# A change to a kernel

A Trainium2 kernel in raw Bass. Each change is traced through the code before it is run; then its result is given, and at the end why.

## The inputs

From the reference program:

~~~python
D_MODEL = 1024
BATCH = 1
SEQ = 1024
DEPTH = 1
CHUNK = 64
EPS = 1e-6
ATTN_HEADS = 16
ATTN_KV_HEADS = 4
Q_PER_KV = ATTN_HEADS // ATTN_KV_HEADS
HEAD_DIM = 64
ATTN_WIDTH = ATTN_HEADS * HEAD_DIM
KV_WIDTH = ATTN_KV_HEADS * HEAD_DIM
WINDOW = 128
WINDOW_CHUNKS = (WINDOW + CHUNK - 1) // CHUNK
BAND = WINDOW_CHUNKS * CHUNK
ROPE_THETA = 10000.0
SSD_EXPAND = 2
SSD_WIDTH = SSD_EXPAND * D_MODEL
SSD_HEAD_DIM = 64
SSD_HEADS = SSD_WIDTH // SSD_HEAD_DIM
SSD_GROUPS = 4
HEADS_PER_GROUP = SSD_HEADS // SSD_GROUPS
SSD_STATE = 128
CONV_WIDTH = 4
CONV_CHANNELS = SSD_WIDTH + 2 * SSD_GROUPS * SSD_STATE
IN_SIZES = (ATTN_WIDTH, KV_WIDTH, KV_WIDTH, ATTN_WIDTH, SSD_WIDTH, CONV_CHANNELS, SSD_HEADS, 2 * D_MODEL)
IN_WIDTH = 2 * ATTN_WIDTH + 2 * KV_WIDTH + SSD_WIDTH + CONV_CHANNELS + SSD_HEADS + 2 * D_MODEL
kernel_name = "hybrid_swa_sink_ssd_gated_merge"
_drawn_inputs = setup_inputs
def setup_inputs(seed: int = 0) -> dict:
    key = jax.random.key(seed)
    ks = jax.random.split(key, 20)
    f32 = jnp.float32
    x = jax.random.normal(ks[0], (BATCH, SEQ, D_MODEL), f32)
    norm_gain = 1.0 + 0.02 * jax.random.normal(ks[1], (DEPTH, D_MODEL), f32)
    w_in = jax.random.normal(ks[2], (DEPTH, D_MODEL, IN_WIDTH), f32) * D_MODEL ** -0.5
    b_gate = 0.02 * jax.random.normal(ks[3], (DEPTH, 2 * D_MODEL), f32)
    q_norm_gain = 1.0 + 0.02 * jax.random.normal(ks[4], (DEPTH, HEAD_DIM), f32)
    k_norm_gain = 1.0 + 0.02 * jax.random.normal(ks[5], (DEPTH, HEAD_DIM), f32)
    attn_sinks = 0.5 * jax.random.normal(ks[6], (DEPTH, ATTN_HEADS), f32)
    w_attn_proj = jax.random.normal(ks[7], (DEPTH, ATTN_WIDTH, D_MODEL), f32) * ATTN_WIDTH ** -0.5
    conv_w = jax.random.normal(ks[8], (DEPTH, CONV_WIDTH, CONV_CHANNELS), f32) * CONV_WIDTH ** -0.5
    conv_b = 0.02 * jax.random.normal(ks[9], (DEPTH, CONV_CHANNELS), f32)
    dt0 = jnp.exp(jax.random.uniform(ks[10], (DEPTH, SSD_HEADS), f32, np.log(1e-3), np.log(1e-1)))
    dt_bias = dt0 + jnp.log(-jnp.expm1(-dt0))
    a_log = jnp.log(jax.random.uniform(ks[11], (DEPTH, SSD_HEADS), f32, 1.0, 16.0))
    d_skip = 1.0 + 0.1 * jax.random.normal(ks[12], (DEPTH, SSD_HEADS), f32)
    ssd_norm_gain = 1.0 + 0.02 * jax.random.normal(ks[13], (DEPTH, SSD_WIDTH), f32)
    w_ssd_proj = jax.random.normal(ks[14], (DEPTH, SSD_WIDTH, D_MODEL), f32) * SSD_WIDTH ** -0.5
    w_out = jax.random.normal(ks[15], (DEPTH, D_MODEL, D_MODEL), f32) * D_MODEL ** -0.5
    return {"x": x, "norm_gain": norm_gain, "w_in": w_in, "b_gate": b_gate,
            "q_norm_gain": q_norm_gain, "k_norm_gain": k_norm_gain, "attn_sinks": attn_sinks,
            "w_attn_proj": w_attn_proj, "conv_w": conv_w, "conv_b": conv_b, "dt_bias": dt_bias,
            "a_log": a_log, "d_skip": d_skip, "ssd_norm_gain": ssd_norm_gain,
            "w_ssd_proj": w_ssd_proj, "w_out": w_out}
def setup_inputs(seed=0):
    import zlib
    import numpy as np
    out = dict(_drawn_inputs(seed))
    spreads = {}
    factors = {'norm_gain': 3.531,
     'b_gate': 8.0,
     'q_norm_gain': 8.0,
     'k_norm_gain': 8.0,
     'attn_sinks': 8.0,
     'conv_b': 14.408,
     'ssd_norm_gain': 29.4,
     'd_skip': 8.0}
    for name, (base, spread) in spreads.items():
        noise = np.random.default_rng([zlib.crc32(name.encode()), seed]).standard_normal(out[name].shape)
        drawn = base * np.exp(spread * noise) if base else spread * noise
        out[name] = __import__('jax').numpy.asarray(drawn.astype(out[name].dtype))
    for name, factor in factors.items():
        out[name] = (out[name] * factor).astype(out[name].dtype)
    return out
~~~

## The kernel

This version passes the check below. Parts that the changes do not touch are left out, as marked.

~~~python
import concourse.bass as bass
from concourse import mybir
from contextlib import ExitStack
import numpy as np
P = 128
T = 1024
DM = 1024
NT = T // P
NK = DM // P
HALF = T // 2
CH = 64
HD = 64
NH = 16
NKV = 4
GROUPS = 4
HG = 8
NHS = GROUPS * HG
V0, K0, Q0, X0U, Z0 = 1, 3, 5, 13, 37
PLAIN, UNITS = 45, 109
B2, B3 = 0, 32
# ... lines 21 to 37 left out
class Chain:
    def __init__(self, eng, sem):
        self.eng, self.sem, self.n = eng, sem, 0
    def link(self, ins):
        ins.then_inc(self.sem, 1)
        self.n = self.n + 1
        self.eng.wait_ge(self.sem, self.n)
    def loop(self, eng_loop, count, steps):
        base = self.n
        with eng_loop(0, count) as i:
            self.n = i * steps + base
# ... lines 49 to 54 stand in the diff
    ALU, ACT, AX = mybir.AluOpType, mybir.ActivationFunctionType, mybir.AxisListType
    ds = bass.ds
# ... lines 57 to 71 left out
    with root:
        def sbuf(name, shape, dt=f32):
            return root.enter_context(nc.sbuf_tensor("sb_" + name, shape, dt))
        def sems(*names):
            return [root.enter_context(nc.semaphore(n)) for n in names]
        cst = sbuf("cst", [P, BLOCK1_CONSTS])
        const_tiles = [(0, cst)]
        def C(name, lo=0, hi=None):
            b, e = CONST_AT[name]
            first, tile = const_tiles[b >= BLOCK1_CONSTS]
# ... lines 82 to 96 left out
        X0 = sbuf("X0", [P, 2, NK, T], f32r)
# ... lines 98 to 101 left out
        X1 = sbuf("X1", [P, 2, NK, T], f32r)
# ... lines 103 to 109 left out
        acc_all = acc[:, :, :].rearrange("p k t -> p (k t)")
        part_all = part[:, :, :].rearrange("p s t -> p (s t)")
        res_all = res[:, :, :].rearrange("p s t -> p (s t)")
        def carve(region, at, *shape):
            end = at + int(np.prod(shape))
            view = region[:, at:end]
            if len(shape) == 2:
                view = view.rearrange("p (a b) -> p a b", b=shape[1])
            elif len(shape) == 3:
                view = view.rearrange("p (a b c) -> p a b c", b=shape[1], c=shape[2])
            return view, end
        def flat(ap):
            return ap.rearrange("p a b -> p (a b)")
# ... lines 123 to 143 left out
        w_in = sems("w_in0", "w_in1")
        w_hi, w_lo, unit_done = sems("w_hi", "w_lo", "unit_done")
        p_hi, p_lo, prod = sems("p_hi", "p_lo", "prod")
        def load_w(sp, u, c, at):
            if u >= 2:
                sp.wait_ge(w_hi, at * c + (u - 1))
                sp.wait_ge(w_lo, at * c + (u - 1))
            src = a["w_units"][ds(at * c + (PLAIN + u), 1)] if c else a["w_units"][PLAIN + u:PLAIN + u + 1]
            sp.dma_start(raw_unit(u % 2), src.rearrange("a p c -> (a p) c")).then_inc(w_in[u % 2], 16)
# ... lines 153 to 189 left out
        (consts_in, block1_in, gain_in, rope_in, v_in1, v_hi, v_lo, dt_lo, x_sq, x_rt, xn_ready, xt_done, x_hi, x_lo,
         t_done, t_hi, t_lo, t_lo2, b12_copied, p1_copied, vd_done, v_copied, z_taken, dve_step) = sems(
            "consts_in", "block1_in", "gain_in", "rope_in", "v_in1", "v_hi", "v_lo", "dt_lo", "x_sq", "x_rt", "xn_ready", "xt_done", "x_hi", "x_lo",
            "t_done", "t_hi", "t_lo", "t_lo2", "b12_copied", "p1_copied", "vd_done", "v_copied", "z_taken", "dve_step")
        dt_dve, dt_act, dt_pe, csT_ready, cs_stored, pads_set, pads_in, sel_ready = sems(
# ... lines 195 to 198 left out
        (sum_done, u2_done, u3_done, c22_done, c21_done, c12_done, c11_taken) = sems(
            "sum_done", "u2_done", "u3_done", "c22_done", "c21_done", "c12_done", "c11_taken")
        (squared, act_a, act_b, swap_a, swap_b, dve_a, dve_b, k_rt, k_norm, ssq_done, ssq_copied,
         qst_rt, silu_done, b12_moved) = sems(
            "squared", "act_a", "act_b", "swap_a", "swap_b", "dve_a", "dve_b", "k_rt", "k_norm", "ssq_done", "ssq_copied",
            "qst_rt", "silu_done", "b12_moved")
        z_stored = sems("z_stored0", "z_stored1")
        v_stored = sems("v_stored0", "v_stored1")
        raw_in = sems("raw_in0", "raw_in1")
        x_in = sems("x_in0", "x_in1", "x_in23", "x_in45", "x_in67")
        stored = sems("stored0", "stored1")
# ... lines 210 to 245 left out
        def _(sp):
# ... lines 247 to 255 left out
            sp.dma_start(dtraw[:], a["w_units"][0].rearrange("p (k c) -> p k c", k=NK)[:, :, 0:NHS]).then_inc(v_in1, 16)
# ... lines 257 to 299 left out
        def _(pool):
# ... lines 301 to 306 left out
            def v_low(n, hi, lo, src):
                pool.wait_ge(v_hi, n + 1)
                nc.gpsimd.tensor_tensor(lo, src, hi.bitcast(f32), ALU.subtract).then_inc(v_lo, 1)
# ... lines 310 to 320 left out
            def product_low(n, idx):
                pool.wait_ge(p_hi, 7 * n + idx + 1)
                nc.gpsimd.tensor_tensor(ring(idx, 1), operand(n, order(n)[idx]), ring(idx, 0).bitcast(f32), ALU.subtract).then_inc(p_lo, 1)
            for q in range(4):
# ... lines 325 to 328 left out
                nc.gpsimd.tensor_tensor(t_block(1, q, 0, n), ttmp[q % 2][:, 0:n], t_block(0, q, 0, n).bitcast(f32), ALU.subtract).then_inc(t_lo, 1)
# ... lines 330 to 335 left out
        def _(act):
# ... lines 337 to 341 left out
            def x_high(n):
                act.wait_ge(xt_done, n + 1)
                nc.scalar.activation(x_block(0, n), x_banks(n).rearrange("p b (k t) -> p b k t", t=P), ACT.Copy).then_inc(x_hi, 1)
            def b12_copy(q):
# ... lines 346 to 349 left out
                nc.scalar.activation(ttmp[q % 2][:, 3].rearrange("p k t -> p (k t)"), x_banks(2 * q + 1)[:, 0, :], ACT.Copy).then_inc(b12_copied, 1)
            def t_high(q):
                act.wait_ge(t_done, q + 1)
                nc.scalar.activation(t_block(0, q), ttmp[q % 2][:], ACT.Copy).then_inc(t_hi, 1)
            def v_copy(n):
# ... lines 355 to 358 left out
                nc.scalar.activation(vst[:, n % 2, :], F[:, n % 2, 0:2 * P], ACT.Copy).then_inc(v_copied, 1)
                act.wait_ge(v_copied, n + 1)
                act.dma_start(v_d[CH + i * P:CH + (i + 1) * P, :], vst[:, n % 2, :]).then_inc(v_stored[n % 2], 16)
            def split(n, idx):
# ... lines 363 to 371 left out
                nc.scalar.activation(ring(idx, 0), operand(n, order(n)[idx]), ACT.Copy).then_inc(p_hi, 1)
# ... lines 373 to 381 left out
            def v_high(u):
                act.wait_ge(v_in1, 32)
                nc.scalar.activation(vw[:, 0, :, u * P:(u + 1) * P], raw_unit(u).rearrange("p (k c) -> p k c", k=NK),
                                     ACT.Copy).then_inc(v_hi, 1)
            for n in range(NT):
# ... lines 387 to 389 left out
                if n == 1:
                    v_high(1)
                    nc.scalar.activation(vw[:, 0, :, 2 * P:VD], dtraw[:], ACT.Copy).then_inc(v_hi, 1)
# ... lines 393 to 410 left out
            def free_raw_a(n):
# ... lines 412 to 416 left out
                else:
                    act.wait_ge(z_stored[0], 16 * (m + 1))
            def p1_copy(n):
# ... lines 420 to 425 left out
                nc.scalar.activation(u2[:], F[:, 0, :], ACT.Copy).then_inc(p1_copied, 1)
            def c11(n):
# ... lines 428 to 440 left out
                elif kind == "x":
                    nc.scalar.activation(raw[:, 0, 0:HALF], F[:, 0, :], ACT.Copy).then_inc(c11_taken, 1)
# ... lines 443 to 465 left out
            def post_a(n):
                kind, m = kinds[n], before_pair(kinds[n], n)
                act.wait_ge(c12_done, n + 1)
                if kind in ("k", "q"):
                    count = (m if kind == "k" else m + 1) * 2 + 2
# ... lines 471 to 496 left out
            for n in range(NPAIR):
# ... lines 498 to 523 left out
                if n == 2:
                    act.wait_ge(dt_pe, KSS_DONE)
                    act.wait_ge(dve_a, 1)
                    for u in range(2):
                        nc.scalar.activation(krms[:, u, :], flat(M[:, 2 * u:2 * u + 2, :]), ACT.Sqrt, bias=eps[:], scale=1.0 / HD).then_inc(k_rt, 1)
# ... lines 529 to 531 left out
                if n == 1:
                    act.wait_ge(dt_pe, CST_DONE)
                    nc.scalar.activation(csT[:, :], M[0:NHS, 2:4, :].rearrange("p b c -> p (b c)"), ACT.Copy).then_inc(csT_ready, 1)
                    act.wait_ge(csT_ready, 1)
                    act.dma_start(cs_d[:, :], csT[:, :]).then_inc(cs_stored, 16)
                if n == 7:
                    act.wait_ge(ssq_done, 8)
                    nc.scalar.activation(ssq_sb[:], M[:, 0, :], ACT.Copy).then_inc(ssq_copied, 1)
# ... lines 540 to 555 left out
        def _(dve):
            ch = Chain(dve, dve_step)
            ch.link(nc.vector.memset(eps[:], EPS))
            def x_low(n):
# ... lines 560 to 562 left out
                nc.vector.tensor_tensor(x_block(1, n), x_banks(n).rearrange("p b (k t) -> p b k t", t=P),
                                        x_block(0, n).bitcast(f32), ALU.subtract).then_inc(x_lo, 1)
            def combine_x(q):
# ... lines 566 to 572 left out
                nc.vector.tensor_tensor(tmp(1), A[:, 1, :], tmp(2), ALU.subtract).then_inc(t_done, 1)
# ... lines 574 to 576 left out
            def sums123(n):
# ... lines 578 to 583 left out
                nc.vector.tensor_tensor(sums[:, 1, :], sums[:, 0, :], raw_w(n, 0, 0), ALU.subtract).then_inc(sum_done, 1)
            def sum4(n):
                dve.wait_ge(p_lo, 7 * n + 2)
                dve.wait_ge(sum_done, 3 * n + 2)
                nc.vector.tensor_tensor(sums[:, 1, :], raw_w(n, 0, 1), sums[:, 1, :], ALU.subtract).then_inc(sum_done, 1)
            dve.wait_ge(gain_in, 16)
            for n in range(NT):
# ... lines 591 to 594 left out
                if n == 2:
                    dve.wait_ge(v_hi, 3)
                    nc.vector.tensor_tensor(vw[:, 1, :, 2 * P:VD], dtraw[:], vw[:, 0, :, 2 * P:VD].bitcast(f32),
                                            ALU.subtract).then_inc(dt_lo, 1)
# ... lines 599 to 612 left out
            nc.vector.tensor_tensor(t_block(1, 3, 2, 4), ttmp[1][:, 2:4], t_block(0, 3, 2, 4).bitcast(f32), ALU.subtract).then_inc(t_lo2, 1)
# ... lines 614 to 619 left out
            def free_raw_b(n):
                if n and kinds[n - 1] == "z":
                    dve.wait_ge(z_stored[1], 16 * (before_pair("z", n - 1) + 1))
# ... lines 623 to 634 left out
            def take_c12(n):
                dve.wait_ge(prod, 7 * n + 7)
                if n and kinds[n - 1] == "z":
                    dve.wait_ge(z_stored[0], 16 * (before_pair("z", n - 1) + 1))
                nc.vector.tensor_tensor(raw[:, 0, HALF:T], u2[:], F[:, 3, :], ALU.add).then_inc(c12_done, 1)
            def rope_first(u, count, k, n):
# ... lines 641 to 647 left out
                else:
                    dve.wait_ge(stored[u], 16 * (count - 1))
                nc.vector.tensor_tensor(res[:, u, :], raw[:, u, :], cos[:], ALU.mult)
            def rope_rest(u, count, k):
                dve.wait_ge((swap_a, swap_b)[u], 64 * count)
                if not k:
                    dve.wait_ge((dve_b, dve_a)[u], count - u)
                to = gqs[:, u, :] if k else conv_acc(1)
                ch.link(nc.vector.tensor_tensor(to, gqs[:, u, :], sin[:], ALU.mult))
                nc.vector.tensor_tensor(res[:, u, :], res[:, u, :], to, ALU.subtract).then_inc((dve_a, dve_b)[u], 1)
            def tap(unit, k):
                return C("conv_w")[:, 4 * unit + k:4 * unit + k + 1]
            def conv(m, u, back, n):
# ... lines 661 to 663 left out
                ins = nc.vector.scalar_tensor_tensor(to[:, back:], raw[:, u, 0:T - back], tap(2 * m + u, 3 - back), to[:, back:], ALU.mult, ALU.add)
# ... lines 665 to 678 left out
            dve.sem_inc(dt_dve, 1)
# ... lines 680 to 695 left out
            nc.vector.tensor_tensor(d0, dt_sb, neg_a[:].unsqueeze(1).to_broadcast([P, NT, NHS]), ALU.mult).then_inc(dt_dve, 1)
            for n in range(1, NPAIR):
# ... lines 698 to 711 left out
                elif kind in ("k", "q"):
                    k = kind == "k"
                    count = 1 if k else m + 2
                    take_c12(n - 1)
                    if k:
# ... lines 717 to 720 left out
                        nc.vector.tensor_tensor(t5, d0, cs_sb, ALU.subtract).then_inc(dt_dve, 1)
# ... lines 722 to 756 left out
        def _(pe):
# ... lines 758 to 810 left out
            def square_sums(i):
                pe.wait_ge(squared, 2 * (i + 2))
                pe.wait_ge(c11_taken, i + 4)
                for s in range(2):
                    n = 2 * i + s
                    first = 28 - (8 * (n // 4) + n % 4)
# ... lines 817 to 821 left out
            for n in range(8):
# ... lines 823 to 836 left out
                if n == 0:
# ... lines 838 to 840 left out
                    nc.tensor.matmul(M[:, 1, 0:NT * NHS], C("ones"), dA, start=True, stop=True).then_inc(dt_pe, 1)
# ... lines 842 to 870 left out
        assert w <= (NK - 1) * T
        pT, w = carve(X1_low, (NK - 1) * T, 2, 4, P)
        pT_heads = pT.rearrange("p n (a u) m -> p n u a m", u=2)
        ytmp, _ = carve(X1_low, (NK - 1) * T, 2, 512)
        dec, w = carve(X1_high, 0, 2, HG, P)
        xdt, w = carve(X1_high, w, GROUPS, 512)
        xdd, w = carve(X1_high, w, GROUPS, 512)
# ... lines 878 to 886 stand in the diff
        y_off = (O[:, 1, :], Tb[:, 1, :])
        (sc_done, xr_done, pt_done, pv_done, brt_done, cb_done, yd_done, yg_done, st_done) = sems(
            "sc_done", "xr_done", "pt_done", "pv_done", "brt_done", "cb_done", "yd_done", "yg_done", "st_done")
        (step2, negm_ready, sinkm_ready, norm_ready, xdt_ready, cbm_ready, wT_ready, y_taken,
         state_ready, yout_ready, ncs_ready, seg_ready) = sems(
            "step2", "negm_ready", "sinkm_ready", "norm_ready", "xdt_ready", "cbm_ready", "wT_ready",
            "y_taken", "state_ready", "yout_ready", "ncs_ready", "seg_ready")
        (probs_ready, sinke_ready, pT_ready, brow_ready, oT_ready, dec_ready, half_taken) = sems(
            "probs_ready", "sinke_ready", "pT_ready", "brow_ready", "oT_ready", "dec_ready", "half_taken")
# ... lines 896 to 901 stand in the diff
                                (y_taken, 1), (yout_ready, 1), (oT_ready, 2), (o_stored, 16), (y_stored, 16)):
                sp.sem_inc(sem, credit)
# ... lines 904 to 910 left out
            def load_bc(j, at_j):
                sp.wait_ge(yg_done, j * 4 + 1)
                sp.dma_start(bc[:], x_d[16:24, :, ds(at_j, P)].rearrange("n p t -> p n t")).then_inc(bc_in, 16)
            def tile_loads(j, at_j, first):
# ... lines 915 to 923 left out
                if first:
                    sp.wait_ge(prod, 7 * (NPAIR - 1) + 5)
# ... lines 926 to 938 stand in the diff
                    sp.dma_start(ecsb[HD * h:HD * h + HD],
                                 ecs_d.rearrange("(n u) t -> u n t", u=2)[h, :, ds(at_j, P)].partition_broadcast(HD)).then_inc(ecs_in, 16)
                for n in range(3, 6):
                    load_w(sp, B2 + n, 4, j)
            tile_loads(0, 0, True)
            with nc.sync.Fori(1, NT) as j:
                tile_loads(j, sp.snap(j * P), False)
        @block.tensor
        def _(pe):
            pe.wait_ge(c11_taken, NPAIR)
# ... lines 949 to 955 stand in the diff
                    to = (S, O)[r0 // 2]
# ... lines 957 to 963 left out
                def transpose4(bank, src, done):
                    for c in range(4):
                        last = nc.tensor.transpose(bank[:, c * P:(c + 1) * P], src(c), C("ident"))
                    last.then_inc(done, 1)
# ... lines 968 to 979 left out
                        last.then_inc(pv_done, 1)
# ... lines 981 to 987 stand in the diff
                def diag(g):
# ... lines 989 to 994 left out
                def off(g):
# ... lines 996 to 998 left out
                    last.then_inc(yg_done, 1)
                def new_state(g):
                    pe.wait_ge(xdd_ready, at(4, g + 1))
                    nc.tensor.matmul(S[:, g % 2, :], brow[:, g, :], xdd[:, g, :], start=True, stop=True).then_inc(st_done, 1)
# ... lines 1003 to 1011 left out
                pe.wait_ge(state_ready, at(4, 1))
# ... lines 1013 to 1042 left out
                diag(0)
                diag(1)
# ... lines 1045 to 1054 stand in the diff
                diag(2)
# ... lines 1056 to 1064 stand in the diff
            ch = Chain(dve, step2)
# ... lines 1066 to 1072 stand in the diff
                    return ap[:, ds(j, 1), lo:lo + n].rearrange("p a h -> p (a h)").unsqueeze(2).to_broadcast([P, n, width])
                def maxima(r):
                    bank = (S, O)[r // 2][:, r % 2, :].rearrange("p (c m) -> p c m", c=4)
                    ch.link(nc.vector.tensor_scalar(bank[0:CH, :, 0:CH], bank[0:CH, :, 0:CH],
                                                    C("pad_mask")[0:CH, ds(j, 1)], None, ALU.add))
                    h4 = slice(4 * r, 4 * r + 4)
                    ch.link(nc.vector.tensor_reduce(stat[:, 0, h4], bank, AX.X, ALU.max))
                    ch.link(nc.vector.scalar_tensor_tensor(stat[:, 1, h4], stat[:, 0, h4], -1.0,
# ... lines 1081 to 1110 left out
                def y_take(g):
                    to = flat(yo[:, 4 * g:4 * g + 4, :])
                    nc.vector.tensor_tensor(to, to, y_diag[g % 2], ALU.add)
                    nc.vector.tensor_tensor(ytmp[:, g % 2, :], y_off[g % 2], flat(ecsb[:, 4 * g:4 * g + 4, :]), ALU.mult).then_inc(y_taken, 1)
# ... lines 1115 to 1117 left out
                def add_state(g):
                    dve.wait_ge(st_done, at(4, g + 1))
                    dve.wait_ge(sdec_ready, at(4, g + 1))
                    nc.vector.tensor_tensor(state[:, g, :], state[:, g, :], S[:, g % 2, :], ALU.add).then_inc(state_ready, 1)
# ... lines 1122 to 1149 left out
                dve.wait_ge(xd_ready, at(4, 5))
                dve.wait_ge(ecs_in, at(32, 32))
# ... lines 1152 to 1159 stand in the diff
                y_out(1)
                y_out(0)
                dve.wait_ge(yg_done, at(4, 5))
# ... lines 1163 to 1170 stand in the diff
        @block.scalar
# ... lines 1172 to 1178 stand in the diff
                    act.wait_ge(negm_ready, at(4, r + 1))
                    for c in range(4):
                        h = 4 * r + c
                        last = nc.scalar.activation(probs[:, r, c, :], (S, O)[r // 2][:, r % 2, c * P:(c + 1) * P], ACT.Exp,
# ... lines 1183 to 1189 left out
                def probs_out(r):
                    act.wait_ge(pt_done, at(4, r + 1))
                    nc.scalar.activation(flat(pT[:, r % 2]), Tb[:, r % 2, :], ACT.Copy).then_inc(pT_ready, 1)
# ... lines 1193 to 1198 left out
                def take_half(h):
                    n, p = h // 2, (h // 2) % 2
                    act.wait_ge(unit_done, at(8, 2 * B2 + h + 1))
                    if h % 2 == 0:
                        act.wait_ge(stored[p], at(32, 16 * (n // 2) + BLOCK1_STORES))
                    nc.scalar.activation(res[:, p, (h % 2) * HALF:(h % 2 + 1) * HALF], F2[:, h % 2, :], ACT.Copy).then_inc(half_taken, 1)
                def unit_out(n):
                    p = n % 2
                    high(act, B2 + n + 2, 4, j)
                    act.wait_ge(half_taken, at(8, 2 * n + 4))
                    to = z_d[ds(j * 2 + (8 + n), 1)] if n < 2 else g_d[ds(j * 2 + (n - 2), 1)]
                    act.dma_start(to, res[:, p, :]).then_inc(stored[p], 16)
# ... lines 1211 to 1213 left out
                take_half(0)
# ... lines 1215 to 1217 left out
                take_half(1)
# ... lines 1219 to 1226 stand in the diff
                act.wait_ge(pv_done, at(2, 2))
# ... lines 1228 to 1230 left out
                take_half(3)
                unit_out(1)
                take_half(4)
# ... lines 1234 to 1236 left out
                take_half(5)
                unit_out(2)
# ... lines 1239 to 1254 stand in the diff
                    return ap[:, ds(j, 1), lo:lo + n].rearrange("p a h -> p (a h)").unsqueeze(2).to_broadcast([P, n, HD])
                def x_dd(g):
                    pool.wait_ge(xdt_ready, at(4, g + 1))
                    nc.gpsimd.tensor_tensor(xdd[:, g, :].rearrange("p (h d) -> p h d", d=HD),
                                            xdt[:, g, :].rearrange("p (h d) -> p h d", d=HD),
                                            per_head(de_sb, HG * g, HG), ALU.mult).then_inc(xdd_ready, 1)
                def decay_state(g):
# ... lines 1262 to 1281 stand in the diff
        (step3, silu3, gated, y_sq, sq_done, act_hi, act_lo, gateA_ready, gateB_ready, gr_ready, ms_done, ms_rt, rms_ready,
# ... lines 1283 to 1295 stand in the diff
            return M[:, t, :] if t < 4 else F[:, t - 4, :]
# ... lines 1297 to 1307 left out
        def _(sp):
# ... lines 1309 to 1316 left out
            for s in range(2):
                sp.sem_inc(a_stored[s], 16)
            sp.wait_ge(o_stored, 16 * (NT + 1))
            sp.wait_ge(xd_ready, 4 * NT + 1)
            for k in range(NK - 1):
                sp.dma_start(X1[:, 1, k, :].bitcast(f32), o_d[k]).then_inc(o_in[k], 16)
            sp.wait_ge(yout_ready, 4 * NT + 1)
            sp.dma_start(X1[:, 1, NK - 1, :].bitcast(f32), o_d[NK - 1]).then_inc(o_in[NK - 1], 16)
            for s in range(2):
                load_w(sp, B3 + 2 + s, 0, 0)
# ... lines 1327 to 1329 left out
            for s in range(2):
                load_gateA(0, s)
                load_y(X0, 0, 0, s)
            with nc.sync.Fori(0, 3) as i:
# ... lines 1334 to 1345 stand in the diff
                sp.wait_ge(pair3_free[s], i * 2 + 2)
                sp.wait_ge(a_stored[s], i * 16 + 16)
                sp.dma_start(row(a_d[ds(i * 2 + s, 1)]), acc_tile(i, s)).then_inc(a_stored[s], 16)
# ... lines 1349 to 1355 stand in the diff
            sp.wait_ge(sq_done, 16)
            for s in range(2):
# ... lines 1358 to 1371 stand in the diff
            with nc.sync.Fori(0, 3) as i:
                for s in range(2):
                    load_w(sp, B3 + 26 + s, 2, i)
# ... lines 1375 to 1379 left out
            sp.wait_ge(out_stored, 16 * 2 * NT)
# ... lines 1381 to 1387 stand in the diff
                nc.gpsimd.tensor_tensor(part[:, s, :], tile(X, 1, i, s), tile(X, 1, i, s), ALU.mult).then_inc(y_sq, 1)
                pool.wait_ge(y_sq, i * 2 + (k0 + s + 2))
                ch.link(nc.gpsimd.tensor_tensor(ms, ms, part[:, s, :], ALU.add))
            for n0, X in ((0, X0), (8, X1)):
                for i in ch.loop(nc.gpsimd.Fori, 4, 2):
                    for s in range(2):
                        squares(X, n0, i, s)
                        low(pool, B3 + n0 + 2 + s, 2, i)
# ... lines 1396 to 1401 left out
            with nc.gpsimd.Fori(0, 3) as i:
                for s in range(2):
                    low(pool, B3 + 26 + s, 2, i)
        @block.scalar
        def _(act):
            def silu_and_high(X, q0, i, s):
                act.wait_ge(y_in[s], i * 32 + (16 * q0 + 32))
                nc.scalar.activation(tile(X, 0, i, s), tile(X, 0, i, s), ACT.Silu).then_inc(silu3, 1)
# ... lines 1410 to 1419 stand in the diff
                    nc.scalar.activation(acc_tile(i, s), acc_tile(i, s), ACT.Sigmoid,
                                         bias=C("b_gate", 0, 8)[:, ds(i * 2 + s, 1)]).then_inc(gateA_ready, 1)
                    silu_and_high(X0, 0, i, s)
                    high(act, B3 + 2 + s, 2, i)
            with nc.scalar.Fori(0, 4) as i:
                for s in range(2):
                    silu_and_high(X1, 8, i, s)
                    high(act, B3 + 10 + s, 2, i)
                    act.wait_ge(a_stored[s], i * 16 + 32)
                    nc.scalar.activation(acc_tile(i, s), pair3(s), ACT.Copy).then_inc(pair3_free[s], 2)
            act.wait_ge(ms_done, 1)
            nc.scalar.activation(ms, flat(M[:, 0:2, :]), ACT.Sqrt, bias=eps[:], scale=1.0 / (2 * DM)).then_inc(ms_rt, 1)
            def merged_high(i, s, h):
                act.wait_ge(acc_ready, i * 4 + (2 * s + h + 1))
                to = slice(h * HALF, (h + 1) * HALF)
                nc.scalar.activation(split_tile(X0, 0, i, s)[:, to], acc_tile(i, s)[:, to], ACT.Copy).then_inc(m_hi, 1)
# ... lines 1436 to 1443 left out
            with nc.scalar.Fori(0, 3) as i:
                for s in range(2):
                    high(act, B3 + 26 + s, 2, i)
        @block.vector
        def _(dve):
            ch = Chain(dve, step3)
            def gate_and_low(X, q0, i, s):
# ... lines 1451 to 1469 stand in the diff
                    dve.wait_ge(gateA_ready, i * 2 + (s + 1))
                    dve.wait_ge(unit_done, i * 4 + 2 * (B3 + s + 1))
                    nc.vector.tensor_tensor(acc_tile(i, s), acc_tile(i, s), pair3(s), ALU.mult).then_inc(pair3_free[s], 2)
            with nc.vector.Fori(0, 4) as i:
                for s in range(2):
                    gate_and_low(X1, 8, i, s)
            dve.wait_ge(ms_rt, 1)
            nc.vector.reciprocal(ms, ms).then_inc(rms_ready, 1)
            for i in ch.loop(nc.vector.Fori, 4, 8):
                for s in range(2):
                    for h in range(2):
                        to = slice(h * HALF, (h + 1) * HALF)
                        sum_b = acc_tile(i, s)[:, to]
                        dve.wait_ge(unit_done, i * 4 + (2 * (B3 + 16 + s) + h + 1))
                        ch.link(nc.vector.tensor_tensor(sum_b, sum_b, F[:, 2 * s + h, :], ALU.add))
                        dve.sem_inc(pair3_free[s], 1)
# ... lines 1486 to 1490 left out
                        nc.vector.tensor_tensor(split_tile(X0, 1, i, s)[:, to], sum_b, tile(X0, 0, i, s)[:, to],
                                                ALU.subtract).then_inc(m_lo, 1)
            dve.wait_ge(rows_in, 16 * NT)
            for c in range(2):
                for t in range(NT):
                    if t < NT - 1:
                        dve.wait_ge(row_done, (NT - 1) * c + t + 1)
                    else:
                        dve.wait_ge(unit_done, 2 * (B3 + 28 + 4 * c))
# ... lines 1500 to 1502 left out
        def _(pe):
            pe.sem_inc(out_ready, 8)
            def unit3(n, act, i, free=True, tiles=None):
                s = n % 2
                pe.wait_ge(w_hi, i * 2 + (B3 + n + 1))
                pe.wait_ge(w_lo, i * 2 + (B3 + n + 1))
                if free:
                    pe.wait_ge(pair3_free[s], i * 2 + 2 * (n // 2))
# ... lines 1511 to 1517 stand in the diff
                        last.then_inc(unit_done, 1)
                    else:
                        matmuls(F[:, 2 * s + h, :], s, row_act(act), h).then_inc(unit_done, 1)
            unit3(0, X1, 0, free=False, tiles=0)
            pe.wait_ge(half_taken, 8 * NT + 2)
            unit3(1, X1, 0, free=False)
# ... lines 1524 to 1535 stand in the diff
            last.then_inc(ms_done, 1)
            for n in (16, 17):
                unit3(n, X1, 0)
            with nc.tensor.Fori(0, 3) as i:
                for s in range(2):
                    unit3(18 + s, X1, i)
            with nc.tensor.Fori(0, 2) as c:
                for kp in range(4):
                    n = 24 + kp
                    slot = n % 2
                    pe.wait_ge(w_hi, c * 4 + (B3 + n + 1))
                    pe.wait_ge(w_lo, c * 4 + (B3 + n + 1))
# ... lines 1548 to 1609 left out
~~~

## The check

Each version is built for the chip and then run in the instruction-level simulator with its race detector on. The run must end, and the outputs must be finite and agree with the reference within bounds. A version can fail by a data race, a semaphore race, a deadlock, NaN or inf, wrong values, a read of memory that it has not written, or a refusal by the build. The simulator fills memory that was never written with NaN and refuses most reads of bytes that still belong to an earlier tile.

## Change 1, to the kernel above

~~~diff
--- before.py
+++ after.py
@@ -49,6 +49,10 @@
             self.k = 0
             yield i
         self.n = base + count * steps
+    def loop_and_last(self, eng_loop, count, steps):
+        for i in self.loop(eng_loop, count - 1, steps):
+            yield i, False
+        yield count - 1, True
 SCRATCH = "Internal"
 def build(nc, a, out):
     f32, f32r = mybir.dt.float32, mybir.dt.float32r
@@ -878,9 +882,9 @@
         brow, w = carve(X1_high, w, GROUPS, P)
         cbm, w = carve(X1_high, w, GROUPS, P)
         bc, w = carve(X1_high, w, 8, P)
-        csb, w = carve(acc_all, 0, NHS, P)
-        ecsb, w = carve(acc_all, w, 16, P)
+        ecsb, w = carve(acc_all, 0, 16, P)
         yo, w = carve(acc_all, w, 16, P)
+        csb, w = carve(acc_all, w, NHS, P)
         state, _ = carve(part[:, :, :].rearrange("p s t -> p (s t)"), 0, GROUPS, 512)
         F2, O, S, Tb = F[:, 2:4], F[:, 0:2], M[:, 0:2], M[:, 2:4]
         y_diag = (O[:, 0, :], Tb[:, 0, :])
@@ -896,6 +900,14 @@
         (xd_ready, xdd_ready, sdec_ready, state_zero) = sems("xd_ready", "xdd_ready", "sdec_ready", "state_zero")
         (q_in, k_in, x2_in, v_in, bc_in, cs_in, ecs_in, z_in, o_stored, y_stored) = sems(
             "q_in", "k_in", "x2_in", "v_in", "bc_in", "cs_in", "ecs_in", "z_in", "o_stored", "y_stored")
+        def tiles(loop):
+            with loop(0, NT - 1) as j:
+                yield j, False
+            yield NT - 1, True
+        o_in = sems(*[f"o_in{k}" for k in range(NK)])
+        o_hi, o_lo = sems("o_hi", "o_lo")
+        O_POOL = (3, 5)
+        O_DVE = NK - len(O_POOL)
         @block.sync
         def _(sp):
             for sem, credit in ((sc_done, 1), (xr_done, 1), (pv_done, 1), (yg_done, 1), (xd_ready, 1), (dec_ready, 1),
@@ -926,13 +938,13 @@
                     load_bc(j, at_j)
                 load_w(sp, B2 + 2, 4, j)
                 sp.wait_ge(dec_ready, j * 4 + 1)
-                if first:
-                    for p in range(2):
-                        sp.wait_ge(z_stored[p], 16 * 4)
                 sp.dma_start(csb[:], cs_d[:, ds(at_j, P)].partition_broadcast(P)).then_inc(cs_in, 16)
                 if not first:
                     load_bc(j, at_j)
                 sp.wait_ge(o_stored, j * 16 + 16)
+                if first:
+                    for p in range(2):
+                        sp.wait_ge(z_stored[p], 16 * 4)
                 sp.dma_start(zo[:], z_d[0:8, :, ds(at_j, P)].rearrange("n p t -> p n t")).then_inc(z_in, 16)
                 sp.wait_ge(y_taken, j * 4 + 1)
                 for h in range(2):
@@ -949,7 +961,7 @@
             pe.wait_ge(u2_done, NPAIR)
             pe.wait_ge(silu_done, NX)
             pe.wait_ge(b12_moved, 32)
-            with nc.tensor.Fori(0, NT) as j:
+            for j, last_tile in tiles(nc.tensor.Fori):
                 def at(n, k):
                     return j * n + k
                 def scores(r0):
@@ -981,7 +993,8 @@
                 def b_rows_and_cb():
                     pe.wait_ge(bc_in, at(16, 16))
                     pe.wait_ge(probs_ready, at(4, 4))
-                    transpose4(S[:, 0, :], lambda c: bc[:, c, :], brt_done)
+                    if not last_tile:
+                        transpose4(S[:, 0, :], lambda c: bc[:, c, :], brt_done)
                     for g in range(GROUPS):
                         last = nc.tensor.matmul(S[:, 1, g * P:(g + 1) * P], bc[:, g, :], bc[:, 4 + g, :], start=True, stop=True)
                     last.then_inc(cb_done, 1)
@@ -1045,10 +1058,11 @@
                 pe.wait_ge(state_zero, 1)
                 off(0)
                 off(1)
-                pe.wait_ge(brow_ready, at(1, 1))
                 pe.wait_ge(cbm_ready, at(1, 1))
-                new_state(0)
-                new_state(1)
+                if not last_tile:
+                    pe.wait_ge(brow_ready, at(1, 1))
+                    new_state(0)
+                    new_state(1)
                 half_unit(5)
                 half_unit(6)
                 pe.wait_ge(y_taken, at(4, 3))
@@ -1056,9 +1070,10 @@
                 diag(3)
                 off(2)
                 off(3)
-                pe.wait_ge(state_ready, at(4, 3))
-                new_state(2)
-                new_state(3)
+                if not last_tile:
+                    pe.wait_ge(state_ready, at(4, 3))
+                    new_state(2)
+                    new_state(3)
                 half_unit(7)
         @block.vector
         def _(dve):
@@ -1066,7 +1081,7 @@
             dve.sem_inc(state_ready, 1)
             nc.vector.tensor_scalar(ncs_sb[:], cs_sb, -1.0, None, ALU.mult).then_inc(ncs_ready, 1)
             ch.link(nc.vector.tensor_scalar(stat[:, 5, :], C("sinks"), -1.0, None, ALU.mult))
-            for j in ch.loop(nc.vector.Fori, NT, 4 * 3 + 2 * 2):
+            for j, last_tile in ch.loop_and_last(nc.vector.Fori, NT, 4 * 3 + 2 * 2):
                 def at(n, k):
                     return j * n + k
                 def per_head(ap, lo, n, width=HD):
@@ -1152,8 +1167,9 @@
                 dve.wait_ge(yg_done, at(4, 3))
                 y_take(1)
                 y_take(0)
-                add_state(0)
-                add_state(1)
+                if not last_tile:
+                    add_state(0)
+                    add_state(1)
                 weights_T(2)
                 weights_T(3)
                 dve.wait_ge(y_taken, at(4, 3))
@@ -1163,8 +1179,9 @@
                 dve.wait_ge(yout_ready, at(4, 3))
                 y_take(3)
                 y_take(2)
-                add_state(2)
-                add_state(3)
+                if not last_tile:
+                    add_state(2)
+                    add_state(3)
                 dve.wait_ge(y_taken, at(4, 5))
                 y_out(3)
                 y_out(2)
@@ -1172,7 +1189,7 @@
         def _(act):
             act.sem_inc(half_taken, 2)
             act.wait_ge(ncs_ready, 1)
-            with nc.scalar.Fori(0, NT) as j:
+            for j, last_tile in tiles(nc.scalar.Fori):
                 def at(n, k):
                     return j * n + k
                 def exps(r):
@@ -1219,8 +1236,9 @@
                 act.wait_ge(yout_ready, at(4, 1))
                 probs_out(0)
                 probs_out(1)
-                act.wait_ge(brt_done, at(1, 1))
-                nc.scalar.activation(flat(brow[:]), S[:, 0, :], ACT.Copy).then_inc(brow_ready, 1)
+                if not last_tile:
+                    act.wait_ge(brt_done, at(1, 1))
+                    nc.scalar.activation(flat(brow[:]), S[:, 0, :], ACT.Copy).then_inc(brow_ready, 1)
                 unit_out(0)
                 decay(0)
                 take_half(2)
@@ -1239,16 +1257,27 @@
                 act.wait_ge(oT_ready, at(2, 4))
                 act.dma_start(o_d[:, :, ds(j * P, P)].rearrange("n p t -> p n t"), zo[:]).then_inc(o_stored, 16)
                 take_half(6)
-                take_half(7)
-                unit_out(3)
+                if last_tile:
+                    act.wait_ge(yg_done, 4 * NT + 1)
+                    for k in range(NK):
+                        act.wait_ge(o_in[k], 16)
+                        nc.scalar.activation(X1[:, 0, k, :], X1[:, 1, k, :].bitcast(f32), ACT.Copy).then_inc(o_hi, 1)
+                else:
+                    take_half(7)
+                    unit_out(3)
                 act.wait_ge(yout_ready, at(4, 5))
                 act.dma_start(y_d[:, :, ds(j * P, P)].rearrange("n p t -> p n t"), yo[:]).then_inc(y_stored, 16)
+                if last_tile:
+                    take_half(7)
+                    unit_out(3)
         @block.gpsimd
         def _(pool):
             pool.wait_ge(c12_done, NPAIR)
             nc.gpsimd.memset(state[:], 0.0).then_inc(state_zero, 1)
             pool.wait_ge(state_zero, 1)
-            with nc.gpsimd.Fori(0, NT) as j:
+            for p in range(2):
+                pool.wait_ge(z_stored[p], 16 * 4)
+            for j, last_tile in tiles(nc.gpsimd.Fori):
                 def at(n, k):
                     return j * n + k
                 def per_head(ap, lo, n):
@@ -1262,20 +1291,28 @@
                     pool.wait_ge(yg_done, at(4, g + 2))
                     to = state[:, g, :].rearrange("p (h d) -> p h d", d=HD)
                     nc.gpsimd.tensor_tensor(to, to, per_head(cd_sb, HG * g, HG), ALU.mult).then_inc(sdec_ready, 1)
-                x_dd(0)
-                x_dd(1)
+                if not last_tile:
+                    x_dd(0)
+                    x_dd(1)
                 low(pool, B2 + 0 + 2, 4, j)
                 pool.wait_ge(x2_in, at(16, 16))
                 pool.wait_ge(y_stored, at(16, 16))
                 nc.gpsimd.tensor_tensor(yo[:], xb[:], C("d_skip").unsqueeze(2).to_broadcast([P, 16, P]), ALU.mult).then_inc(xd_ready, 4)
                 low(pool, B2 + 1 + 2, 4, j)
-                x_dd(2)
-                x_dd(3)
-                decay_state(0)
-                decay_state(1)
+                if not last_tile:
+                    x_dd(2)
+                    x_dd(3)
+                    decay_state(0)
+                    decay_state(1)
                 low(pool, B2 + 2 + 2, 4, j)
-                decay_state(2)
-                decay_state(3)
+                if last_tile:
+                    for k in O_POOL:
+                        pool.wait_ge(o_hi, k + 1)
+                        nc.gpsimd.tensor_tensor(X1[:, 1, k, :], X1[:, 1, k, :].bitcast(f32), X1[:, 0, k, :].bitcast(f32),
+                                                ALU.subtract).then_inc(o_lo, 1)
+                else:
+                    decay_state(2)
+                    decay_state(3)
                 low(pool, B2 + 3 + 2, 4, j)
         gate = res
         ms = ssd_sb[:, :].rearrange("p n t h -> p (n t h)")
@@ -1283,13 +1320,11 @@
          acc_ready, m_hi, m_lo, rows_in, row_done, out_ready, out_stored) = sems(
             "step3", "silu3", "gated", "y_sq", "sq_done", "act_hi", "act_lo", "gateA_ready", "gateB_ready", "gr_ready",
             "ms_done", "ms_rt", "rms_ready", "acc_ready", "m_hi", "m_lo", "rows_in", "row_done", "out_ready", "out_stored")
-        o_in = sems(*[f"o_in{k}" for k in range(NK)])
         gateA_in = sems("gateA_in0", "gateA_in1")
         y_in = sems("y_in0", "y_in1")
         merge_in = sems("merge_in0", "merge_in1")
         a_stored = sems("a_stored0", "a_stored1")
         pair3_free = sems("pair3_free0", "pair3_free1")
-        DVE_TILES = 2
         def pair3(p):
             return F[:, 2 * p:2 * p + 2, :].rearrange("p b c -> p (b c)")
         def row_bank(t):
@@ -1334,12 +1369,12 @@
                 for s in range(2):
                     sp.wait_ge(gateA_ready, i * 2 + (s + 1))
                     load_gateA(i + 1, s)
-                    sp.wait_ge(act_lo, i * 2 + (NK + s + 1))
+                    sp.wait_ge(act_lo, i * 2 + (O_DVE + s + 1))
                     load_y(X0, 0, i + 1, s)
                     load_w(sp, B3 + 4 + s, 2, i)
             for s in range(2):
                 sp.wait_ge(unit_done, 2 * (B3 + 8))
-                sp.wait_ge(act_lo, NK + 7 + s)
+                sp.wait_ge(act_lo, O_DVE + 7 + s)
                 load_y(X1, 8, 0, s)
             def pass1_turn(i, s):
                 load_w(sp, B3 + 10 + s, 2, i)
@@ -1349,7 +1384,7 @@
             with nc.sync.Fori(0, 3) as i:
                 for s in range(2):
                     pass1_turn(i, s)
-                    sp.wait_ge(act_lo, i * 2 + (NK + 9 + s))
+                    sp.wait_ge(act_lo, i * 2 + (O_DVE + 9 + s))
                     load_y(X1, 8, i + 1, s)
             for s in range(2):
                 pass1_turn(3, s)
@@ -1358,14 +1393,14 @@
                 load_merge(0, s)
             def load_rows(i, s):
                 sp.dma_start(acc_tile(i, s), a["x"][ds(i * (2 * P) + s * P, P), :]).then_inc(rows_in, 16)
+            load_w(sp, B3 + 18, 0, 0)
+            load_w(sp, B3 + 19, 0, 0)
             with nc.sync.Fori(0, 3) as i:
                 for s in range(2):
-                    load_w(sp, B3 + 18 + s, 2, i)
                     sp.wait_ge(m_lo, i * 4 + (2 * s + 2))
                     load_merge(i + 1, s)
+                    load_w(sp, B3 + 20 + s, 2, i)
                     load_rows(i, s)
-            for s in range(2):
-                load_w(sp, B3 + 24 + s, 0, 0)
             for s in range(2):
                 sp.wait_ge(m_lo, 14 + 2 * s)
                 load_rows(3, s)
@@ -1381,7 +1416,7 @@
         @block.gpsimd
         def _(pool):
             ch = Chain(pool, sq_done)
-            pool.wait_ge(sdec_ready, 4 * NT)
+            pool.wait_ge(sdec_ready, 4 * (NT - 1))
             nc.gpsimd.memset(ms, 0.0).then_inc(y_sq, 1)
             def squares(X, k0, i, s):
                 pool.wait_ge(gated, i * 2 + (k0 + s + 1))
@@ -1410,10 +1445,6 @@
                 act.wait_ge(gated, i * 2 + (q0 + s + 1))
                 nc.scalar.activation(split_tile(X, 0, i, s), tile(X, 1, i, s), ACT.Identity,
                                      scale=C("ssd_gain", q0, q0 + 8)[:, ds(i * 2 + s, 1)]).then_inc(act_hi, 1)
-            act.wait_ge(st_done, 4 * NT)
-            for k in range(DVE_TILES, NK):
-                act.wait_ge(o_in[k], 16)
-                nc.scalar.activation(X1[:, 0, k, :], X1[:, 1, k, :].bitcast(f32), ACT.Copy).then_inc(act_hi, 1)
             with nc.scalar.Fori(0, 4) as i:
                 for s in range(2):
                     act.wait_ge(gateA_in[s], i * 16 + 16)
@@ -1451,19 +1482,15 @@
                 y, n = tile(X, 1, i, s), q0 + s + 1
                 dve.wait_ge(silu3, i * 2 + n)
                 nc.vector.tensor_tensor(y, y, tile(X, 0, i, s), ALU.mult).then_inc(gated, 1)
-                dve.wait_ge(act_hi, i * 2 + (NK - DVE_TILES + n))
+                dve.wait_ge(act_hi, i * 2 + n)
                 dve.wait_ge(y_sq, i * 2 + (n + 1))
                 nc.vector.scalar_tensor_tensor(split_tile(X, 1, i, s), y, C("ssd_gain", q0, q0 + 8)[:, ds(i * 2 + s, 1)],
                                                tile(X, 0, i, s), ALU.mult, ALU.subtract).then_inc(act_lo, 1)
-            dve.wait_ge(st_done, 4 * NT)
             for k in range(NK):
-                if k < DVE_TILES:
-                    dve.wait_ge(o_in[k], 16)
-                    ch.link(nc.vector.tensor_copy(X1[:, 0, k, :], X1[:, 1, k, :].bitcast(f32)))
-                else:
-                    dve.wait_ge(act_hi, k - DVE_TILES + 1)
-                nc.vector.tensor_tensor(X1[:, 1, k, :], X1[:, 1, k, :].bitcast(f32), X1[:, 0, k, :].bitcast(f32),
-                                        ALU.subtract).then_inc(act_lo, 1)
+                if k not in O_POOL:
+                    dve.wait_ge(o_hi, k + 1)
+                    nc.vector.tensor_tensor(X1[:, 1, k, :], X1[:, 1, k, :].bitcast(f32), X1[:, 0, k, :].bitcast(f32),
+                                            ALU.subtract).then_inc(act_lo, 1)
             with nc.vector.Fori(0, 4) as i:
                 for s in range(2):
                     gate_and_low(X0, 0, i, s)
@@ -1511,7 +1538,10 @@
                 for h in range(2):
                     if tiles is not None and h == 0:
                         for k in range(NK):
-                            pe.wait_ge(act_lo, tiles + k + 1)
+                            if tiles == 0 and k in O_POOL:
+                                pe.wait_ge(o_lo, O_POOL.index(k) + 1)
+                            else:
+                                pe.wait_ge(act_lo, tiles + k + 1 - (0 if tiles else sum(q < k for q in O_POOL)))
                             for wp, ap in ((0, 0), (0, 1), (1, 0)):
                                 last = nc.tensor.matmul(F[:, 2 * s, :], weight(s, wp, k), act[:, ap, k, 0:HALF],
                                                         start=(k == 0 and wp == 0 and ap == 0), stop=(k == NK - 1 and wp == 1))
@@ -1524,12 +1554,12 @@
             with nc.tensor.Fori(0, 3) as i:
                 for s in range(2):
                     unit3(2 + s, X1, i)
-            unit3(8, X0, 0, tiles=8)
+            unit3(8, X0, 0, tiles=O_DVE)
             unit3(9, X0, 0)
             with nc.tensor.Fori(0, 3) as i:
                 for s in range(2):
                     unit3(10 + s, X0, i)
-            pe.wait_ge(act_lo, 24)
+            pe.wait_ge(act_lo, O_DVE + 16)
             pe.wait_ge(sq_done, 16)
             for h in range(2):
                 last = nc.tensor.matmul(M[:, h, :], C("ones"), ms[:, h * HALF:(h + 1) * HALF], start=True, stop=True)
~~~

### Trace

1. Hunks in order.
- `loop_and_last`, `tiles`: trip 7 is peeled as Python code for DVE, PE, ACT and Pool. SP keeps `Fori(1, NT)`.
- acc carve: `ecsb` 0..2048, `yo` 2048..4096, `csb` 4096..8192 (was `csb` 0, `ecsb` 4096, `yo` 6144).
- SP: the `z_stored` waits move from before `csb` to before `zo`. Pool gets its own.
- PE, DVE, ACT and Pool, last tile: brow transposes, `new_state`, `add_state`, `x_dd` and `decay_state` go.
- ACT, last tile: copies `X1[:, 1, k]` to `X1[:, 0, k]`, `o_hi`. Pool: lows for k = 3, 5, `o_lo`. DVE: the other six lows, `act_lo`.
- Phase 3: `act_lo` offset 8 becomes 6, `act_hi` offset 6 becomes 0, `sdec_ready` wait 28.
- Pass 2: weight loads B3+18..25 are reordered.

2. Peeling. `loop(…, 7, 16)` leaves `self.n = base + 112`, and tile 7 links from there with integers. The removed calls contain no `ch.link`, so sixteen per tile still holds. `tiles` leaves its `with` before it yields `NT - 1, True`. `ds(7, 1)` and `at(n, k)` take an integer, as `tile_loads(0, 0, True)` already does.

3. Which waits still want the removed increments? `state_ready` has credit 1 plus 28, so 29. PE's early `at(4, 1)` at j=7 is 29, which also means all four `add_state` of tile 6 are done, so off(2) and off(3) read finished state. The `at(4, 3)` = 31 wait is guarded. `brow_ready`, `brt_done`, `sdec_ready`, `st_done` and `xdd_ready` have their printed tile 7 waits guarded. The two old `st_done, 4 * NT` waits are deleted, and Pool asks for 28, which exists.

4. Are ACT's writes to `X1[:, 0]` too early? The high carve is 2048+2048+2048+512+512+1024 = 8192 floats, all of that plane. Its last uses are `cbm` by DVE, `dec` and `xdt` by diag, `bc` by off. ACT waits `yg_done` 4*8+1 = 33, credit 1 plus every off. diag(3) precedes off(3) on PE, whose matmuls complete in order, and diag follows the DVE products. Tile 6's `xdd` and `brow` were consumed by earlier PE work. Ordered.

5. SP overwrites `X1[:, 1, 0..6]` after `o_stored` 144 and `xd_ready` 33. `x_dd(0)` used to put an `xdt_ready` wait before `xd_ready`; it is gone in tile 7. Could `xb` be overwritten while PE still transposes it? The o store is issued by ACT after `take_half(5)`, hence after PE's `half_unit(5)`. In PE order that follows diag(0), diag(1), off(0), off(1), and the fully printed tail after it has no transpose. That path replaces the lost one. `o_in[7]` waits `yout_ready` 33, after DVE's use of `ytmp`.

6. Deadlock? ACT needs `o_in[7]`, which needs the last `y_out`, which needs `yg_done` 33. PE's work before off(3) includes `half_unit(6)`; its F2 bank was freed by `take_half(4)`, and weight unit 31 was split in `unit_out(1)` and Pool's second `low`. ACT's tail from the o store on is printed and holds no decay that diag(3) would need. `half_unit(7)` comes after off(3), so the delayed `take_half(7)` blocks nothing. SP reaches the o loads after unit 33's load, which needs `w_hi`/`w_lo` 32, both already supplied. Unit 35's load needs unit 33's high from the late `unit_out(3)`, but stands after the o loads. Lines 1309 to 1316 are not printed. No printed cycle.

7. Pool: `o_hi` 4 and 6, then lows; `low` for unit 33 follows and only unit3(1) needs it. Then `memset(ms)` overlays the ssd tables that DVE and Pool read, and `part` holds state. The old `decay_state(3)` carried `yg_done` 33; now `o_hi` carries it, since ACT waited 33 before its first copy. The protection survives by another route.

8. Counts for unit3(0). DVE order is 0,1,2,4,6,7. k=2 wants 3; k=3 wants `o_lo` 1; k=4 wants 5-1 = 4; k=5 wants `o_lo` 2; k=6 wants 7-2 = 5; k=7 wants 6. Each matches. `tiles=6` for X0: 7..14. SP: 6+s+1+2i, 6+7+s, 6+9+s+2i. The final wait is 6+16 = 22. `act_hi` starts at zero and DVE waits `i*2 + n`. The O banks are safe because `act_lo` 1 follows all DVE takes in program order.

9. acc. Tile 0 `ecsb` is loaded after SP's z waits. `yo` is written by Pool after its own z waits. `csb` at 4096 is loaded without them. What phase 1 object lies there? The carves in lines 153 to 189 are left out. The printed z path stages in `raw`, and the moved waits show z staging as what they protected; nothing printed puts another live buffer in the upper half. This remains a residual risk.
Phase 3: gateA turn 0 writes 0..2048, over `ecsb`; its last reads end before `yout_ready` 33, which SP awaits. Turn 1 writes over `yo`, whose store may be in flight. SP issues it after `load_y(X0, …)`, which reads `y_d` and so needs that store complete; the wait itself is unprinted. Turns 2 and 3 cover `csb`, read by tile 7's decay, before ACT's `gateA_ready`.

10. Pass 2. Loads 18, 19, then 20+s+2i: 20..25, each once. Load 20 wants unit 18 split. Turn i=1 needs unit 18, preloaded; i=2 needs 20, loaded at i=0; i=3 needs 22, loaded at i=1. `load_rows(i, s)` still follows its `m_lo` wait. No cycle, on the reading that ACT splits unit 18+s+2i in its own turn (lines 1436 to 1443 unprinted).

11. Operands: Pool's lows use SBUF only, and `X1[:, 1, k]` is filled under `o_in[k]` before `o_hi`. Two semaphores are added.

12. Weighing. The riskiest new access is ACT's write over the high plane during tile 7, closed by `act.wait_ge(yg_done, 4 * NT + 1)`. The relocated `csb` is the place the print cannot fully settle. No printed line yields a fault, so the forecast is that the version passes.

Verdict before the run: it passes the check (chance of passing: 82 in 100).

### Result

The version passed the check.

## Why change 1 passed

A near version failed with a semaphore race:

~~~text
SemaphoreRace: DVE (I-6710) increments semaphore 232:act_lo from 6 to 8 and is not ordered after PE (I-7045)'s wait for it >= 1, which can be met by DVE (I-6698) (incremented it to 1) and also by this update: on hardware the wait may pass after either.
~~~

From that version to this one:

~~~diff
--- before.py
+++ after.py
@@ -908,4 +908,5 @@
         o_hi, o_lo = sems("o_hi", "o_lo")
         O_POOL = (3, 5)
+        O_DVE = NK - len(O_POOL)
         @block.sync
         def _(sp):
@@ -1369,10 +1370,10 @@
                     sp.wait_ge(gateA_ready, i * 2 + (s + 1))
                     load_gateA(i + 1, s)
-                    sp.wait_ge(act_lo, i * 2 + (NK + s + 1))
+                    sp.wait_ge(act_lo, i * 2 + (O_DVE + s + 1))
                     load_y(X0, 0, i + 1, s)
                     load_w(sp, B3 + 4 + s, 2, i)
             for s in range(2):
                 sp.wait_ge(unit_done, 2 * (B3 + 8))
-                sp.wait_ge(act_lo, NK + 7 + s)
+                sp.wait_ge(act_lo, O_DVE + 7 + s)
                 load_y(X1, 8, 0, s)
             def pass1_turn(i, s):
@@ -1384,5 +1385,5 @@
                 for s in range(2):
                     pass1_turn(i, s)
-                    sp.wait_ge(act_lo, i * 2 + (NK + 9 + s))
+                    sp.wait_ge(act_lo, i * 2 + (O_DVE + 9 + s))
                     load_y(X1, 8, i + 1, s)
             for s in range(2):
@@ -1491,6 +1492,4 @@
                     nc.vector.tensor_tensor(X1[:, 1, k, :], X1[:, 1, k, :].bitcast(f32), X1[:, 0, k, :].bitcast(f32),
                                             ALU.subtract).then_inc(act_lo, 1)
-            dve.wait_ge(o_lo, len(O_POOL))
-            dve.sem_inc(act_lo, len(O_POOL))
             with nc.vector.Fori(0, 4) as i:
                 for s in range(2):
@@ -1556,10 +1555,10 @@
                 for s in range(2):
                     unit3(2 + s, X1, i)
-            unit3(8, X0, 0, tiles=8)
+            unit3(8, X0, 0, tiles=O_DVE)
             unit3(9, X0, 0)
             with nc.tensor.Fori(0, 3) as i:
                 for s in range(2):
                     unit3(10 + s, X0, i)
-            pe.wait_ge(act_lo, 24)
+            pe.wait_ge(act_lo, O_DVE + 16)
             pe.wait_ge(sq_done, 16)
             for h in range(2):
~~~

The easiest place to break was the count on `act_lo` once tiles 3 and 5 moved to Pool. Pool now counts its lows on `o_lo`. In the printed lines only DVE engine instructions raise `act_lo`, one each, through `.then_inc(act_lo, 1)`.

The near version kept the old totals with `dve.wait_ge(o_lo, len(O_POOL))` and `dve.sem_inc(act_lo, len(O_POOL))`. The message names that jump, "from 6 to 8", by I-6710. It is ordered neither after PE's wait for at least 1 nor after I-6698, the first low, whose increment was meant to meet that wait. The rule that decides is this: a wait must not be one that can also be met by an update ordered neither after the wait nor after the increments that the wait counts.

The Trainium skill's page on PSUM supplies the likely mechanism. A semaphore operation runs on the sequencer, which waits for earlier instructions only to be dispatched, whereas an increment attached to an engine instruction fires on completion. The jump could thus land before tile 7's low is finished and pass PE's wait for 6 (not run on a chip).

The passing version deletes the jump and lowers each total: `tiles=O_DVE`, SP's `O_DVE` offsets, and `O_DVE + 16` = 22, which is 6 lows plus 16 gated ones.

The trace in hindsight. The forecast was right. Step 8 decided it: it recounted 3, 4, 5 and 6 for tiles 2, 4, 6 and 7, `o_lo` 1 and 2 for tiles 3 and 5, then 7 to 14 and 22, and all hold. It did not ask which instructions raise `act_lo`, the point the near version broke. Step 7 has a slip: it says that only `unit3(1)` needs the low of unit 33, but SP's load of unit 35 also waits for `w_lo` of at least 34. That load stands after the o loads, so nothing fails by it. Steps 5, 6, 9 and 10 leaned on left-out lines. The pass settles, for the simulator, step 9's doubt about `csb` at 4096 and step 10's reading of the splits. It settles nothing about a chip.

To carry over. When part of a counted series moves to another engine, give it its own semaphore and lower every later total, and check that no standalone `sem_inc` makes up the old count while waits on lower values may still be pending, unless it is ordered after the increments that those waits count.
